# A change to a kernel

A Trainium2 kernel in raw Bass. Each change is traced through the code before it is run; then its result is given, and at the end why.

## The inputs

From the reference program:

~~~python
D_MODEL = 1024
BATCH = 1
SEQ = 512
DEPTH = 1
F32 = jnp.float32
EPS = 1e-6
NEG_INF = -1e30
N_BRANCH = 4
BRANCH_W = D_MODEL // 2
HEAD_DIM = 64
Q_BLOCK = 128
DA_HEADS = BRANCH_W // (2 * HEAD_DIM)
CONV_W = 3
POOL_WINDOWS = (2, 4, 8, 16)
N_POOL = len(POOL_WINDOWS)
POOL_GROUP = BRANCH_W // N_POOL
SW_WINDOW = 128
SW_Q_HEADS = BRANCH_W // HEAD_DIM
SW_KV_HEADS = 2
SW_REP = SW_Q_HEADS // SW_KV_HEADS
PEER_HEADS = 8
PEER_NKEYS = 128
PEER_EXPERTS = PEER_NKEYS * PEER_NKEYS
PEER_DKEY = 256
PEER_TOPK = 16
PEER_CHUNK = 128
COL_SIZES = (
    DA_HEADS * 2 * HEAD_DIM, DA_HEADS * 2 * HEAD_DIM, DA_HEADS * 2 * HEAD_DIM,
    BRANCH_W, BRANCH_W, BRANCH_W,
    BRANCH_W,
    SW_Q_HEADS * HEAD_DIM, SW_KV_HEADS * HEAD_DIM, SW_KV_HEADS * HEAD_DIM,
    N_BRANCH * D_MODEL,
)
IN_COLS = sum(COL_SIZES)
SPLIT_POINTS = tuple(int(v) for v in np.cumsum(COL_SIZES)[:-1])
kernel_name = 'hybrid_gated_parallel_mixers_peer'
_drawn_inputs = setup_inputs
def setup_inputs(seed: int = 0) -> dict:
    key = jax.random.key(seed)
    ks = jax.random.split(key, 24)
    L, D = DEPTH, D_MODEL
    def nrm(k, shape, scale):
        return jax.random.normal(k, shape, F32) * scale
    return {
        'x': nrm(ks[0], (BATCH, SEQ, D), 1.0),
        'c': nrm(ks[1], (BATCH, D), 1.0),
        'w_ada': nrm(ks[2], (L, D, 6 * D), 0.5 * D ** -0.5),
        'b_ada': nrm(ks[3], (L, 6 * D), 0.01),
        'g_norm1': 1.0 + nrm(ks[4], (L, D), 0.02),
        'w_in': nrm(ks[5], (L, D, IN_COLS), D ** -0.5),
        'lam_q1': nrm(ks[6], (L, HEAD_DIM), 0.1),
        'lam_k1': nrm(ks[7], (L, HEAD_DIM), 0.1),
        'lam_q2': nrm(ks[8], (L, HEAD_DIM), 0.1),
        'lam_k2': nrm(ks[9], (L, HEAD_DIM), 0.1),
        'g_subln': 1.0 + nrm(ks[10], (L, 2 * HEAD_DIM), 0.02),
        'conv_w': nrm(ks[11], (L, CONV_W, BRANCH_W), CONV_W ** -0.5),
        'w_pool': nrm(ks[12], (L, N_POOL, POOL_GROUP, POOL_GROUP), POOL_GROUP ** -0.5),
        'pool_scale': 1.0 + nrm(ks[13], (L, BRANCH_W), 0.1),
        'sinks': nrm(ks[14], (L, SW_Q_HEADS), 1.0),
        'w_branch': nrm(ks[15], (L, N_BRANCH, BRANCH_W, D), BRANCH_W ** -0.5),
        'w_o': nrm(ks[16], (L, D, D), D ** -0.5),
        'g_norm2': 1.0 + nrm(ks[17], (L, D), 0.02),
        'w_q': nrm(ks[18], (L, D, PEER_HEADS * PEER_DKEY), D ** -0.5),
        'sub_keys': nrm(ks[19], (L, 2, PEER_NKEYS, PEER_DKEY // 2), (PEER_DKEY // 2) ** -0.5),
        'u_experts': nrm(ks[20], (L, PEER_EXPERTS, D), D ** -0.5),
        'v_experts': nrm(ks[21], (L, PEER_EXPERTS, D), 1.0),
        'g_final': 1.0 + nrm(ks[22], (D,), 0.02),
    }
def setup_inputs(seed=0):
    import zlib
    import numpy as np
    out = dict(_drawn_inputs(seed))
    spreads = {}
    factors = {'g_norm1': 3.394,
     'lam_q1': 64.0,
     'lam_k1': 18.167,
     'lam_q2': 3.318,
     'lam_k2': 200.0,
     'g_subln': 45.376,
     'sinks': 57.88,
     'g_final': 22.689,
     'pool_scale': 7.864,
     'g_norm2': 8.0,
     'w_q': 2.998,
     'sub_keys': 2.97,
     'u_experts': 3.328,
     'v_experts': 2.986}
    for name, (base, spread) in spreads.items():
        noise = np.random.default_rng([zlib.crc32(name.encode()), seed]).standard_normal(out[name].shape)
        drawn = base * np.exp(spread * noise) if base else spread * noise
        out[name] = __import__('jax').numpy.asarray(drawn.astype(out[name].dtype))
    for name, factor in factors.items():
        out[name] = (out[name] * factor).astype(out[name].dtype)
    return out
~~~

## The kernel

This version passes the check below. Parts that the changes do not touch are left out, as marked.

~~~python
from contextlib import ExitStack
import concourse.bass as bass
from concourse import mybir
P = 128
F32 = mybir.dt.float32
F32R = mybir.dt.float32r
BF16 = mybir.dt.bfloat16
U32 = mybir.dt.uint32
ALU = mybir.AluOpType
ACT = mybir.ActivationFunctionType
AX = mybir.AxisListType
EPS = 1e-6
# ... lines 13 to 20 left out
S = 512
# ... lines 22 to 39 left out
FRONT = 16
AHEAD = GATED + FRONT
# ... lines 42 to 48 left out
        self.sem = sem
# ... lines 50 to 478 left out
        sem = {n: k.sem(n) for n in names}
# ... lines 480 to 827 left out
        sem = {n: k.sem(n) for n in names}
# ... lines 829 to 992 left out
        sem = {n: k.sem(n) for n in names}
# ... lines 994 to 1129 left out
        sem = {n: k.sem(n) for n in names}
# ... lines 1131 to 1165 left out
            with act.Fori(1, PH // 2 - 1) as i:
                for j in range(2):
                    split(2 * i + j + 1, 1 - j, i + j)
                    queries(2 * i + j, j)
            split(PH - 1, 1, PH // 2 - 1)
            queries(PH - 2, 0)
            queries(PH - 1, 1)
        @block.vector
        def _(dve):
            def split(b, j):
                dve.wait_ge(sem["hi_ok"], b + 2)
                nc.vector.tensor_tensor(lo[j][:, :, :], raw[j][:, :, :], hi[j][:, :, :].bitcast(F32), ALU.subtract).then_inc(sem["lo_ok"], 1)
            def out(b):
                for m in range(2):
                    dve.wait_ge(sem["sc"], 2 * b + m + 1)
                    nc.vector.tensor_copy(scores[:, :, bass.ds(2 * b + m, 1), :], p_s[m][:, :, :]).then_inc(sem["s_ok"], 1)
            for n, ks in enumerate(halves):
                dve.wait_ge(sem["hi_ok"], n + 1)
                nc.vector.tensor_tensor(lo[0][:, ks, :], raw[0][:, ks, :], hi[0][:, ks, :].bitcast(F32), ALU.subtract).then_inc(sem["lo_ok"], 1)
            split(1, 1)
            def step(ins, cost):
                ranked.inc(ins)
            def fence():
                dve.wait_ge(ranked.sem, ranked.n)
            for b in range(2, PH):
                split(b, b % 2)
                out(b - 2)
                dve.wait_ge(sem["s_ok"], 2 * b - 2)
                rank_keys(nc, scores, top, topi, [(i, 2 * b - 4 + m) for i in range(EARLY_TILES) for m in range(2)], step, fence)
            out(PH - 2)
            out(PH - 1)
        @block.tensor
        def _(pe):
            def product(b, j, first=False):
                if isinstance(b, int) and b == 0:
                    pe.wait_ge(sem["lo_ok"], 1)
                else:
                    pe.wait_ge(sem["lo_ok"], b + 2)
                for m in range(2):
                    if not first:
                        pe.wait_ge(sem["q_ok"], 2 * b + m - 3)
                    ms = slice(m * P, (m + 1) * P)
                    for c in range(KD):
                        if first and j == 0 and (m, c) == (0, KD // 2):
                            pe.wait_ge(sem["lo_ok"], 2)
                        ins = three(nc, acc[2 * j + m][:, :], (hi[j][:, c, ms], lo[j][:, c, ms]),
                                    (keep["h_hi"][:, c, :], keep["h_lo"][:, c, :]), c == 0, c == KD - 1)
                    ins.then_inc(sem["mm"], 1)
            def score(b, first=False):
                for m in range(2):
                    pe.wait_ge(sem["q_ok"], 2 * b + m + 1)
                    if not first:
                        pe.wait_ge(sem["s_ok"], 2 * b + m - 1)
                    for i in range(TT):
                        ins = nc.tensor.matmul(p_s[m][:, i, :], q[m][:, i * P:(i + 1) * P], keys_t[:, m, :], start=True, stop=True)
                    ins.then_inc(sem["sc"], 1)
            product(0, 0, True)
            pe.wait_ge(sem["keys_in"], 16)
            for x in range(2):
                ins = nc.tensor.transpose(p_k[:, x, :], keys[:, x, :], keep["ident"][:, :])
            ins.then_inc(sem["kt"], 1)
            product(1, 1, True)
            pe.wait_ge(sem["kt_ok"], 1)
            score(0, True)
            with pe.Fori(1, PH // 2) as i:
                product(2 * i, 0)
                score(2 * i - 1)
                product(2 * i + 1, 1)
                score(2 * i)
            score(PH - 1)
SOFT_AT = 76
GAP = 3.3
CANDS = 4 * TOPK + 4 * (TOPK - 4)
CH = 32
NT = S - P
DT = NT // P
CHUNKS = NT // CH
GTOK = 8
GT = 4
AT0_AT, V_AT = Y_AT + 24 * KB, X2_AT + 76 * KB
# ... lines 1246 to 1254 stand in the diff
    plain = PLAIN - DOTS_FROM
    if t < PLAIN:
        return EARLY_DOTS * max(0, t + 1 - DOTS_FROM) // plain
    return EARLY_DOTS + (NSLOT - EARLY_DOTS) * (t + 1 - PLAIN) // GATED
def rows_by(t):
    return 0 if t < KNOWN_AT else min(NSLOT, dots_by(t + 1 if t + 1 < PLAIN else t) + RING)
def phase_experts(nc, a, keep, scores, top, topi, acts, gates, turned, raw, u_in, v, at0, v_in, w_in0, rows, few):
    with ExitStack() as stack:
        k = Kit(nc, stack, "u", Y_AT)
        match = [k.sb(f"match{j}", [P, 2, GTOK, P], BF16) for j in range(2)]
        hot = [k.sb(f"hot{j}", [P, 3, GTOK, P], BF16) for j in range(2)]
        assert k.at <= AT0_AT
        k.at = Y_AT + 48 * KB
        ut = [k.sb(f"ut{j}", [P, KD, P]) for j in range(2)]
        hi = [k.sb(f"hi{j}", [P, KD, P], F32R) for j in range(2)]
        lo = [k.sb(f"lo{j}", [P, KD, P], F32R) for j in range(2)]
        ao = [k.sb(f"ao{j}", [P, 2, NT]) for j in range(2)]
        assert k.at <= X2_AT
        k.at = X2_AT + 16 * KB
        gs_at = k.at
        gs = [k.sb(f"gs{j}", [P, P, CH]) for j in range(2)]
        end = k.at
        k.at = gs_at
        cand = k.sb("cand", [P, PH, CANDS])
        chosen = k.sb("chosen", [P, 2, TOPK, P], BF16)
        upto = k.sb("upto", [P, TOPK, P], BF16)
        key_pairs = k.sb("key_pairs", [P, 2, TOPK, PH, 2], BF16)
        best = k.sb("best", [P, PH, TOPK])
        pos = k.sb("pos", [P, PH, TOPK], U32)
        far, far_a, far_b, near_a, near_b = (k.sb(n, [P, PH * TOPK], U32) for n in ("far", "far_a", "far_b", "near_a", "near_b"))
        ranks = k.sb("ranks", [P, 2, PH * TOPK], BF16)
        farf, swap = k.sb("farf", [P, PH * TOPK], BF16), k.sb("swap", [P, 2, PH * TOPK], BF16)
        hf = k.sb("hf", [P, KD, P])
        assert k.at <= end
        k.at = end
        sel = few["sel"]
        k.at = FEW_AT + 2 * KB
        z = k.sb("z", [P, TT * PH])
        keys = k.sb("keys", [P, NT // GTOK, 2, GTOK, 2], BF16)
        rest = [k.sb(f"rest{j}", [P, NT]) for j in range(2)]
        iota = k.sb("iota", [P, P], BF16)
        assert k.at <= TOP_AT
        k.at = TOP_AT
        parts = k.sb("parts", [P, NT // GTOK, 3, GTOK, 2], BF16)
        assert k.at <= V_AT
        p_s = [k.ps(f"s{j}", [P, S]) for j in range(2)]
        p_g = [k.ps(f"g{j}", [P, 4, P]) for j in range(4)]
        p_h = k.ps("h", [P, D])
        names = ("iota_ok ut_ok hi_ok lo_ok mm act_ok a_out0 a_out1 step picked exp_ok sel_ok slot_t slot_ok hot_ok g_mm g_ok "
                 "g_out0 g_out1 hf_ok ht_t ht_ok known dot_ok").split()
        sem = {n: k.sem(n) for n in names}
        row_in = [k.sem(f"row_in{j}") for j in range(RING)]
        dve_c = k.count("dve_chain")
        block = stack.enter_context(nc.Block())
        au = acts.rearrange("(b x) p t -> b p x t", x=2)
        TILES = NE // P
        TURNS = (TILES - PLAIN) // UNROLL
        def at_half(j):
            return raw[j // 2][:, 4 * (j % 2):4 * (j % 2) + 4, :].rearrange("p b (m e) -> p (b m) e", e=P)
        @block.sync
        def _(sp):
            def load(n, j):
                sp.wait_ge(sem["ut_ok"], 2 * n - 2 - FRONT)
                load_experts(sp, a, raw[j], u_in[j], n)
            def store(n, j):
                sp.wait_ge(sem["act_ok"], 2 * n + 2)
                sp.dma_start(au[n], ao[j][:, :, :]).then_inc(sem[f"a_out{j}"], 16)
            def gates_out(c, j):
                sp.wait_ge(sem["g_ok"], (c + 1) * (CH // 4))
                sp.dma_start(gates[c], gs[j][:, :, :]).then_inc(sem[f"g_out{j}"], 16)
            def pair_of(n):
                return GATED // 2 + n
            for n in range(FRONT // 2):
                sp.wait_ge(sem["lo_ok"], 2 * n + 2)
                if n + 2 < FRONT // 2:
                    load_turned(sp, turned, raw[n % 2], u_in[n % 2], pair_of(n + 2))
                else:
                    load_experts(sp, a, raw[n % 2], u_in[n % 2], n + 2)
                store(n, n % 2)
            with sp.Fori(FRONT // 4, PLAIN // 4 - 1) as i:
# ... lines 1335 to 1337 left out
            for j in range(2):
                sp.wait_ge(sem["ut_ok"], PLAIN - FRONT - 2 + 2 * j)
# ... lines 1340 to 1363 left out
        def _(act):
            def split_hi(t, j, wait=True):
                act.wait_ge(sem["ut_ok"], t + 1 - FRONT)
# ... lines 1367 to 1377 left out
                    act.wait_ge(sem[f"a_out{j // 2}"], (t - j) * 4)
                nc.scalar.activation(ao[j // 2][:, j % 2, :], p_s[j % 2][:, 0:NT], ACT.Gelu).then_inc(sem["act_ok"], 1)
            def plain(i, first=False):
                for j in range(4):
                    t = 4 * i + j
                    if isinstance(i, int) and t + 1 < FRONT:
                        split_turned(t + 1, (j + 1) % 4, not (first and j == 0))
                    else:
                        split_hi(t + 1, (j + 1) % 2)
                    gelu(t, j, first)
            split_turned(0, 0, False)
            plain(0, True)
            act.wait_ge(sem["ht_t"], 1)
            for j in range(2):
                nc.scalar.activation(p_h[:, :].rearrange("p (q m r) -> p m q r", q=4, m=KD)[:, 4 * j:4 * j + 4],
                                     p_g[j][:, :, :].rearrange("p m (q r) -> p m q r", q=4), ACT.Copy).then_inc(sem["ht_ok"], 1)
            for i in range(1, FRONT // 4):
                plain(i)
            with act.Fori(FRONT // 4, SOFT_AT // 4) as i:
                plain(i)
            act.wait_ge(sem["picked"], 1)
            nc.scalar.activation(sel[:, 2, :, :], sel[:, 2, :, :], ACT.Exp).then_inc(sem["exp_ok"], 1)
            for t in range(SOFT_AT, PLAIN):
                if t + 1 < PLAIN:
                    split_hi(t + 1, (t + 1) % 2)
                else:
                    split_turned(t + 1, 0)
                gelu(t, t % 4)
            def turn(i, first=False, last=False):
                for x in range(UNROLL):
                    t = PLAIN + i * UNROLL + x
                    if not (last and x == UNROLL - 1):
                        split_turned(t + 1, (x + 1) % 4)
                    chunk = x // 4
                    if x % 4 == 0 and not first:
                        act.wait_ge(sem[f"g_out{chunk}"], 16 * i)
                    for y in range(2):
                        n = 2 * x + y
                        act.wait_ge(sem["g_mm"], 2 * UNROLL * i + n + 1)
                        at = (n % 8) * 4
                        nc.scalar.activation(gs[chunk][:, :, at:at + 4].rearrange("p i t -> p t i"), p_g[n % 4][:, :, :], ACT.Copy).then_inc(sem["g_ok"], 1)
                    gelu(t, x % 4)
            turn(0, True)
            with act.Fori(1, TURNS - 1) as i:
                turn(i)
            turn(TURNS - 1, False, True)
        @block.vector
        def _(dve):
            def dot(n):
                if n == 0:
                    dve.wait_ge(sem["ht_ok"], 2)
                dve.wait_ge(row_in[n % RING], 16 * (n // RING) + 16)
                row = rows[n % RING][:, :]
                nc.vector.tensor_tensor_reduce(out=row, in0=row, in1=p_h[:, :], scale=1.0, scalar=0.0, op0=ALU.mult, op1=ALU.add,
                                               accum_out=few["dots"][:, n:n + 1]).then_inc(sem["dot_ok"], 1)
            def transposes(t):
                for n in range(dots_by(t - 1), dots_by(t)):
                    dot(n)
                if t < FRONT:
                    return
                j = t % 4
                if j % 2 == 0:
                    dve.wait_ge(u_in[j // 2], (t - j) * 16 + 64)
                if t >= FRONT + 2:
                    dve.wait_ge(sem["lo_ok"], t - 1)
                half = raw[j // 2][:, 4 * (j % 2):4 * (j % 2) + 4, :]
                nc.vector.transpose(ut[j % 2][:, :, :].rearrange("p m (b e) -> p b m e", b=4),
                                    half.rearrange("p b (m r) -> p b m r", m=KD)).then_inc(sem["ut_ok"], 1)
            steps = Count(sem["step"])
            tile, spent = [FRONT], [-GAP * PACED]
            def step(ins, cost):
                steps.inc(ins)
                spent[0] += cost
                gap = GAP - DOT_COST * (dots_by(tile[0]) - dots_by(tile[0] - 1))
                if spent[0] >= gap:
                    transposes(tile[0])
                    tile[0] += 1
                    spent[0] -= gap
            def fence():
                dve.wait_ge(steps.sem, steps.n)
            dve.wait_ge(sem["hi_ok"], 1)
            nc.vector.tensor_tensor(lo[0][:, :, :], at_half(0), hi[0][:, :, :].bitcast(F32), ALU.subtract).then_inc(sem["lo_ok"], 1)
            nc.vector.tensor_tensor(hf[:, :, :], keep["h_hi"][:, :, 0:P].bitcast(F32), keep["h_lo"][:, :, 0:P].bitcast(F32), ALU.add).then_inc(sem["hf_ok"], 1)
            rank_keys(nc, scores, top, topi, [(i, x) for i in range(EARLY_TILES) for x in range(2 * EARLY_HEADS, 2 * PH)], step, fence)
            def both_keys(x):
                return x.rearrange("p (h s) k -> p s h k", s=2)
            def retrieve(i):
                for s in range(2):
                    rows = both_keys(topi[:, i, :, :])[:, s].rearrange("p h (k o) -> p k h o", o=1)
                    step(nc.vector.tensor_copy(key_pairs[:, s, :, :, :], rows.broadcast_to([P, TOPK, PH, 2])), 0.4)
                half = both_keys(top[:, i, :, :])
                for at, rows, wide in ((0, slice(0, 4), TOPK), (4 * TOPK, slice(4, TOPK), 4)):
                    n = rows.stop - rows.start
                    first = half[:, 0, :, rows].rearrange("p h (k o) -> p h k o", o=1).broadcast_to([P, PH, n, wide])
                    second = half[:, 1, :, 0:wide].rearrange("p h (o k) -> p h o k", o=1).broadcast_to([P, PH, n, wide])
                    step(nc.vector.tensor_tensor(cand[:, :, at:at + n * wide].rearrange("p h (a b) -> p h a b", a=n), first, second, ALU.add), 0.6)
                fence()
                largest(nc, [cand[:, h, :] for h in range(PH)], [best[:, h, :] for h in range(PH)], [pos[:, h, :] for h in range(PH)], step, fence)
                p = pos[:, :, :].rearrange("p h k -> p (h k)")
                small = nc.vector.tensor_scalar
                step(small(far[:, :], p, 6, None, ALU.logical_shift_right), 0.2)
                step(small(near_a[:, :], p, 4, None, ALU.logical_shift_right), 0.2)
                step(small(near_b[:, :], p, 15, None, ALU.bitwise_and), 0.2)
                step(small(far_a[:, :], p, 2, None, ALU.logical_shift_right), 0.2)
                step(small(far_b[:, :], p, 3, None, ALU.bitwise_and), 0.2)
                step(nc.vector.tensor_tensor(sel[:, 2, i, :].rearrange("p (h k) -> p h k", h=PH), best[:, :, :],
                                             best[:, :, 0:1].broadcast_to([P, PH, TOPK]), ALU.subtract), 0.3)
                fence()
                step(nc.vector.tensor_copy(farf[:, :], far[:, :]), 0.2)
                step(nc.vector.tensor_copy(ranks[:, 0, :], near_a[:, :]), 0.2)
                step(nc.vector.tensor_copy(ranks[:, 1, :], near_b[:, :]), 0.2)
                step(small(swap[:, 0, :], far_a[:, :], -12.0, None, ALU.add), 0.2)
                step(nc.vector.tensor_copy(swap[:, 1, :], far_b[:, :]), 0.2)
                fence()
                step(nc.vector.tensor_tensor(swap[:, :, :], swap[:, :, :], ranks[:, :, :], ALU.subtract), 0.2)
                fence()
                step(nc.vector.tensor_tensor(swap[:, :, :], swap[:, :, :], farf[:, :].rearrange("p (s n) -> p s n", s=1).broadcast_to([P, 2, P]), ALU.mult), 0.2)
                fence()
                step(nc.vector.tensor_tensor(ranks[:, :, :], ranks[:, :, :], swap[:, :, :], ALU.add), 0.2)
                fence()
                shape = [P, 2, TOPK, P]
                step(nc.vector.tensor_tensor(chosen[:, :, :, :], ranks[:, :, :].rearrange("p s (a n) -> p s a n", a=1).broadcast_to(shape),
                                             upto[:, :, :].rearrange("p (s a) n -> p s a n", s=1).broadcast_to(shape), ALU.is_equal), 2.2)
                fence()
                for s in range(2):
                    e = chosen[:, s, :, :].rearrange("p a (h y x) -> p (a h) y x", h=PH, x=2)
                    key = key_pairs[:, s, :, :, :].rearrange("p a h (y x) -> p (a h) y x", y=1)
                    step(nc.vector.tensor_tensor(e, e, key.broadcast_to([P, TOPK * PH, TOPK // 2, 2]), ALU.mult), 1.1)
                fence()
                for n in (8, 4, 2):
                    step(nc.vector.tensor_tensor(chosen[:, :, 0:n, :], chosen[:, :, 0:n, :], chosen[:, :, n:2 * n, :], ALU.add), n / 7)
                    fence()
                step(nc.vector.tensor_tensor(sel[:, 0:2, i, :], chosen[:, :, 0, :], chosen[:, :, 1, :], ALU.add), 0.3)
                fence()
            for i in range(EARLY_TILES):
                retrieve(i)
                if i == 0:
                    assert tile[0] <= KNOWN_AT + 1
                    nc.vector.scalar_tensor_tensor(few["idx"][:, :], sel[:, 0, 0, :], float(NK), sel[:, 1, 0, :], ALU.mult, ALU.add).then_inc(sem["known"], 1)
            rank_keys(nc, scores, top, topi, [(i, x) for i in range(EARLY_TILES, TT) for x in range(2 * PH)], step, fence)
            for i in range(EARLY_TILES, TT):
                retrieve(i)
            nc.vector.tensor_copy(z[:, 0:1], sel[:, 2, 0, 0:1]).then_inc(sem["picked"], 1)
            assert tile[0] <= SOFT_AT + 2
            for t in range(tile[0], SOFT_AT + 2):
                transposes(t)
            dve.wait_ge(sem["exp_ok"], 1)
            ev = sel[:, 2, :, :].rearrange("p i (h k) -> p (i h) k", k=TOPK)
            chained(dve, dve_c, nc.vector.reduce_sum(z[:, :], ev, AX.X))
            chained(dve, dve_c, nc.vector.reciprocal(z[:, :], z[:, :]))
            nc.vector.tensor_tensor(ev, ev, z[:, :].rearrange("p (x o) -> p x o", o=1).broadcast_to([P, TT * PH, TOPK]),
                                    ALU.mult).then_inc(sem["sel_ok"], 1)
            for t in range(SOFT_AT + 2, PLAIN):
                transposes(t)
            dve.wait_ge(sem["slot_t"], 3)
            by_slot = [p_g[s][:, 1:, :].rearrange("p i (g t) -> p (i g) t", t=GTOK) for s in range(3)]
            rests = [r[:, :].rearrange("p (g t) -> p g t", t=GTOK) for r in rest]
            def twice(x):
                return x.rearrange("p g (t o) -> p g t o", o=1).broadcast_to([P, NT // GTOK, GTOK, 2])
            for s in range(2):
                nc.vector.tensor_copy(keys[:, :, s, :, :], twice(by_slot[s])).then_inc(sem["slot_ok"], 1)
            chained(dve, dve_c, nc.vector.tensor_copy(parts[:, :, 0, :, :], twice(by_slot[2])))
            chained(dve, dve_c, nc.vector.tensor_tensor(rests[0], by_slot[2], parts[:, :, 0, :, 0], ALU.subtract))
            chained(dve, dve_c, nc.vector.tensor_copy(parts[:, :, 1, :, :], twice(rests[0])))
            chained(dve, dve_c, nc.vector.tensor_tensor(rests[1], rests[0], parts[:, :, 1, :, 0], ALU.subtract))
            nc.vector.tensor_copy(parts[:, :, 2, :, :], twice(rests[1])).then_inc(sem["slot_ok"], 1)
# ... lines 1544 to 1558 left out
        def _(pool):
            nc.gpsimd.iota(upto[:, :, :], pattern=[[1, TOPK], [0, P]], base=0, channel_multiplier=0,
                           allow_small_or_imprecise_dtypes=True).then_inc(sem["iota_ok"], 1)
            nc.gpsimd.iota(iota[:, :], pattern=[[1, P]], base=0, channel_multiplier=0,
                           allow_small_or_imprecise_dtypes=True).then_inc(sem["iota_ok"], 1)
            def split_lo(t, j, wait=True):
# ... lines 1565 to 1567 left out
                nc.gpsimd.tensor_tensor(lo[j][:, :, :], ut[j][:, :, :] if FRONT <= t < PLAIN else at_half(t % 4), hi[j][:, :, :].bitcast(F32), ALU.subtract).then_inc(sem["lo_ok"], 1)
# ... lines 1569 to 1574 left out
            for t in range(2, KNOWN_AT):
                split_lo(t, t % 2)
            pool.wait_ge(sem["known"], 1)
            for t in range(KNOWN_AT, TILES):
# ... lines 1579 to 1662 left out
        sem = {n: k.sem(n) for n in names}
# ... lines 1664 to 1900 left out
~~~

## The check

Each version is built for the chip and then run in the instruction-level simulator with its race detector on. The run must end, and the outputs must be finite and agree with the reference within bounds. A version can fail by a data race, a semaphore race, a deadlock, NaN or inf, wrong values, a read of memory that it has not written, or a refusal by the build. The simulator fills memory that was never written with NaN and refuses most reads of bytes that still belong to an earlier tile.

## Change 1, to the kernel above

~~~diff
--- before.py
+++ after.py
@@ -1246,9 +1246,9 @@
 FEW_AT = X2_AT + 54 * KB
 UNROLL = 8
 RING = 4
-KNOWN_AT = 20
-PACED = FRONT - 6
-DOTS_FROM, EARLY_DOTS = 22, 56
+KNOWN_AT = 17
+PACED = FRONT - 1
+DOTS_FROM, EARLY_DOTS = 18, 60
 DOT_COST = 1.25
 NSLOT = PH * TOPK
 def dots_by(t):
~~~

### Trace

1. The single hunk alters module constants.
 - `KNOWN_AT` 20→17: the tile at which `pool` waits on `known`, the floor of `rows_by`, and one assert in the DVE stream.
 - `PACED` 10→15 (FRONT = 16): the starting `spent`, from -33 to -49.5.
 - `DOTS_FROM` 22→18 and `EARLY_DOTS` 56→60: `dots_by`, and through it `rows_by`, the `rows[n % RING]` slots, `row_in`, `dot_ok` and the `few["dots"]` columns.
 No buffer changes shape or address.

2. Sizes: NE // P = 16384/128 = 128 tiles. Each turn copies 16 groups of 4 tokens, which is 64; NT = 384 needs 6 turns of UNROLL 8, so GATED = 48 and PLAIN = 80. SOFT_AT = 76 < 80 agrees.

3. Does `assert tile[0] <= KNOWN_AT + 1` still hold, now with limit 18? The old limit was 21, so at most 5 transposes (16 to 20) preceded `known`, each costing a gap of 3.3 because `dots_by` is 0 through t = 22 (56*1//58 = 0 at t = 22). The new start is 16.5 lower, exactly five gaps. The new first dot is at t = 19 (60*1//62 = 0 at 18, 60*2//62 = 1 at 19), so tiles 16 to 18 keep gap 3.3. The same costs leave `tile[0]` at 16. Rounding of 3.3 could add at most one tile, still below 18.

4. Does `assert tile[0] <= SOFT_AT + 2` hold, given more 2.05 gaps? Old cost to reach tile 23: 33 + 7*3.3 = 56.1. New cost to reach tile 19: 49.5 + 3*3.3 = 59.4; four tiles more at 2.05 give 67.6 at tile 23. The new pace trails by about five tiles. Near the end the rates are 56/58 and 60/62, both just below one dot per tile, so the lag remains. The missing tiles are issued by `for t in range(tile[0], SOFT_AT + 2)`.

5. Can `pool` and DVE block each other around `known`? Pool runs tiles 2..16, then waits. Tile 16 needs `ut_ok` from `transposes(16)`, which DVE may issue only after the `known` instruction. `transposes(16)` and `transposes(17)` carry no `lo_ok` wait (`t >= FRONT + 2` starts at 18), and nothing in DVE before `known` needs pool beyond tile 16. `transposes(18)` waits lo_ok >= 17, tiles 0..16, all before pool's `known` wait. Closed.

6. Does a dot precede its row? `rows_by(17) = dots_by(18) + 4 = 4`: rows 0..3. `rows_by(18) = dots_by(19) + 4 = 5`. Dot 0 is in `transposes(19)`, after `known` in DVE order, and waits `row_in[0]` >= 16. Reusing slot 0 for row 4 needs dot 0 done; that dot stands ahead of the `lo_ok` wait (>= 18) in `transposes(19)`, so pool at tile 18 is not caught in a cycle. The gather itself is in left-out lines.

7. Middle and boundary: dots_by(79) = 60*62//62 = 60. `rows_by(79)` takes `dots_by(79) + 4` = 64; t = 80 gives 60 + 68//48 = 61 dots and 65 rows. Last: dots_by(127) = 60 + 68 = 128 = NSLOT, with rows capped at 128. No dot is skipped or doubled, and column n stays below 128.

8. Does 68 over six turns upset a rolled loop? 72 gave 12 per turn; 68 gives 11 or 12. A `Fori` body would need equal counts. Pool's `for t in range(KNOWN_AT, TILES)` is a Python loop, and `dot` uses `n % RING` as a list index and `if n == 0`, so n is a Python integer. The DVE gated loop lies in left-out lines; the printed form of `dot` fits static unrolling. The per-tile maximum stays 2 (17/12 against 1.5).

9. Are the operands ready for the earlier start? `few["idx"]` reads `sel[:, 0, 0, :]` and `sel[:, 1, 0, :]` after `retrieve(0)`'s closing `fence()`, and pool waits `known`. That respects the Trainium skill's VectorE warning that a same-engine read after a write needs a semaphore. `p_h` is written by ACT with `ht_ok` twice, and `dot(0)` waits for 2. That ACT copy comes after `plain(0)` and does not depend on tile 16 or later.

10. Slower early transposes only delay `ut_ok`; `split_hi`, the loads and `u_in` counts are tile-indexed. ACT's `picked` wait comes after gelu 75 and needs `ut_ok` through tile 75, while DVE issues `picked` before finishing tiles up to 77 without needing `exp_ok`. No cycle appears.

11. Weighing: both asserts hold, the dot totals meet 128, and waits follow the counts. The riskiest new access is row 4's gather over slot 0, which needs dot 0 done. The remaining doubt is the unprinted gated loop with 68 dots. A pass is forecast.

Verdict before the run: it passes the check (chance of passing: 82 in 100).

### Result

The version failed with a data race.

~~~text
RaceCondition: Single-core race (core 0)
READ(u_upto_6776) without proper synchronization with prior op WRITE(u_upto_6776) which is Pool instruction #105, but this READ is only synchronized with Pool instructions through #104.
Prior Instruction I-8732 :  PL Iota out=[dt.bfloat16@u_upto_6776_set:[[2048, 128], [1, 2048]]] pattern=[[1, 16], [0, 128]] base=0 channel_multiplier=0  update:S[u_iota_ok]++1
Current Instruction I-7764 : DVE TensorTensor wait:S[u_step]>=118 out=[dt.bfloat16@u_chosen_6775_set:[[4096, 128], [1, 4096]]] in=[dt.bfloat16@u_ranks_6785_set:[[256, 128], [128, 2], [0, 16], [1, 128]], dt.bfloat16@u_upto_6776_set:[[2048, 128], [0, 2], [1, 2048]]] op=AluOpType.is_equal  update:S[u_step]++1
~~~

## Trying a fix

DVE's `is_equal` into `chosen` reads `upto`, which Pool's iota (#105) writes; DVE is synchronized with Pool only through #104, and its own wait, `u_step` >= 118, counts DVE steps. No printed DVE line before this read waits for `iota_ok`. The order came by accident: `transposes(18)` waits `lo_ok` >= 17, which takes in Pool's splits, all behind the iotas. Tiles 16 and 17 have no such wait. The line `PACED = FRONT - 1` starts `spent` 5*3.3 = 16.5 lower, so `transposes(18)` no longer precedes this read; step 9 checked other operands only. The repair gives DVE its own wait. One before the first `retrieve` covers every tile and keeps the new pacing; a count of 2 takes in both iotas, `iota` included.

~~~diff
--- before.py
+++ after.py
@@ -1510,4 +1510,5 @@
                 step(nc.vector.tensor_tensor(sel[:, 0:2, i, :], chosen[:, :, 0, :], chosen[:, :, 1, :], ALU.add), 0.3)
                 fence()
+            dve.wait_ge(sem["iota_ok"], 2)
             for i in range(EARLY_TILES):
                 retrieve(i)
~~~

Pool issues both iotas first, with no printed wait before them, and each adds one to `iota_ok`; the wait for 2 therefore orders `upto` before the read and cannot close a cycle with `known`. Buffers and other counts stay as they are. The remaining risk is a second ordering that rested on the earlier transposes, or the left-out gather and gated loop under the new dot schedule. A pass is likely. Chance of passing: 84 in 100.

The patched version passed the check.

The run passed: DVE's wait on `iota_ok` orders the read of `upto`, and the pacing constants stand. A count of 1 names that iota; 2 also holds DVE for `iota`. "The order came by accident: `transposes(18)`" is too narrow: `transposes(16)` already waits `u_in[0]` >= 320, whose load follows `lo_ok` >= 14, likely also behind the iotas (its counts rest on left-out lines). Whether `transposes(18)` preceded the read in the kernel above depends on step costs in left-out lines, so the try states it too firmly. The patched version was not run on a chip.

## Why change 1 failed

The rule is in the Trainium skill's architecture page: engines run in parallel, and unsynchronised access to one memory is a real hazard. `fence()` waits on `step`, which counts the DVE's own instructions. Before the change the paced transposes most likely gave the order, from tile 16 on through `sp` and the load of pair 8. A chip could read a stale `upto` if that iota came late; this was not run.

The trace in hindsight. Step 9 failed. It asked whether operands were ready for the earlier start, but no part of it visited `upto[:, :, :]` in the `chosen` instruction.

Step 3 already had the decisive fact, that `tile[0]` likely stays at 16, but used it only for the assert. Step 5 weighed the `lo_ok` waits in `transposes` only as possible deadlocks, and did not mention the `u_in` wait of tile 16. It did not ask what those waits had been ordering before `PACED` moved them.

Searching the DVE block for `iota_ok`, then tracing `upto` back to `nc.gpsimd.iota(upto[:, :, :]`, shows that a wait reaching Pool was needed before the `chosen` instruction of `retrieve(0)`.

Step 10 is false where it says that slower early transposes only delay `ut_ok`: they also carry their waits past the read of `upto`. It also stops a tile short. Before its `picked` wait, ACT runs `split_hi(76, ...)`, needing `ut_ok` >= 61, hence tile 76. Its conclusion that no cycle appears stands, since the DVE issues tiles through 77 before waiting on `exp_ok`. Step 11 inherits the gap of step 9: it names row 4's gather as the riskiest new access and leaves out the read of `upto`.

To carry over. When a pacing constant moves interleaved work later, list the semaphore waits inside that work. For each cross-engine operand read before its new place, check that some other wait still orders the producer.
